# A change to a kernel

A Trainium2 kernel in Tile for eight cores. Each change is traced through the code before it is run; then its result is given, and at the end why.

## The inputs

From the reference program:

~~~python
D_MODEL = 1024
BATCH = 1
SEQ = 1024
DEPTH = 1
GRID_W = 64
HEAD_DIM = 64
NA_HEADS = 4
NA_ROWS_MAX = 8
NA_COLS = 16
SWA_Q_HEADS = 8
SWA_KV_HEADS = 2
SWA_WINDOW = 128
SWA_BLOCK = 128
POOL_WINDOWS = (2, 4, 8, 16)
POOL_GROUP_DIM = 64
D_A = NA_HEADS * HEAD_DIM
D_B = SWA_Q_HEADS * HEAD_DIM
D_BKV = SWA_KV_HEADS * HEAD_DIM
D_C = len(POOL_WINDOWS) * POOL_GROUP_DIM
D_MIX = D_A + D_B + D_C
D_IN = 3 * D_A + D_B + 2 * D_BKV + D_C
N_GROUPS = 4
EXPERTS_PER_GROUP = 8
N_EXPERTS = N_GROUPS * EXPERTS_PER_GROUP
TOP_K_INNER = 2
D_EXPERT = 256
RMS_EPS = 1e-6
kernel_name = 'hybrid_natten_swa_pool_hmoe_encoder'
_drawn_inputs = setup_float32
def setup_float32(seed: int = 0) -> dict:
    key = jax.random.key(0)
    ks = jax.random.split(key, 17)
    n = jax.random.normal
    f32 = jnp.float32
    return {
        'x': n(ks[0], (BATCH, SEQ, D_MODEL), f32),
        'norm1_g': 1.0 + 0.05 * n(ks[1], (DEPTH, D_MODEL), f32),
        'w_in': n(ks[2], (DEPTH, D_MODEL, D_IN), f32) * D_MODEL ** -0.5,
        'nat_bias': 0.2 * n(ks[3], (DEPTH, NA_HEADS, 2 * NA_ROWS_MAX - 1, 2 * NA_COLS - 1), f32),
        'swa_sink': n(ks[4], (DEPTH, SWA_Q_HEADS), f32),
        'pool_w': n(ks[5], (DEPTH, len(POOL_WINDOWS), POOL_GROUP_DIM, POOL_GROUP_DIM), f32) * POOL_GROUP_DIM ** -0.5,
        'pool_scale': 1.0 + 0.1 * n(ks[6], (DEPTH, D_C), f32),
        'w_out': n(ks[7], (DEPTH, D_MIX, D_MODEL), f32) * D_MIX ** -0.5,
        'norm2_g': 1.0 + 0.05 * n(ks[8], (DEPTH, D_MODEL), f32),
        'router_g_w': n(ks[9], (DEPTH, D_MODEL, N_GROUPS), f32) * D_MODEL ** -0.5,
        'router_g_b': 0.01 * n(ks[10], (DEPTH, N_GROUPS), f32),
        'router_e_w': n(ks[11], (DEPTH, D_MODEL, N_EXPERTS), f32) * D_MODEL ** -0.5,
        'router_e_b': 0.01 * n(ks[12], (DEPTH, N_EXPERTS), f32),
        'expert_w_gate': n(ks[13], (DEPTH, N_EXPERTS, D_MODEL, D_EXPERT), f32) * D_MODEL ** -0.5,
        'expert_w_up': n(ks[14], (DEPTH, N_EXPERTS, D_MODEL, D_EXPERT), f32) * D_MODEL ** -0.5,
        'expert_w_down': n(ks[15], (DEPTH, N_EXPERTS, D_EXPERT, D_MODEL), f32) * D_EXPERT ** -0.5,
        'final_g': 1.0 + 0.05 * n(ks[16], (D_MODEL,), f32),
    }
def setup_float32(seed=0):
    import zlib
    import numpy as np
    out = dict(_drawn_inputs(seed))
    spreads = {}
    factors = {'swa_sink': 2.83, 'router_g_b': 3.567, 'router_e_b': 5.039}
    for name, (base, spread) in spreads.items():
        noise = np.random.default_rng([zlib.crc32(name.encode()), seed]).standard_normal(out[name].shape)
        drawn = base * np.exp(spread * noise) if base else spread * noise
        out[name] = __import__('jax').numpy.asarray(drawn.astype(out[name].dtype))
    for name, factor in factors.items():
        out[name] = (out[name] * factor).astype(out[name].dtype)
    return out
def setup_inputs():
    return {k: jnp.asarray(v).astype(jnp.bfloat16) for k, v in setup_float32(0).items()}
~~~

## The kernel

This version passes the check below. Parts that the changes do not touch are left out, as marked.

~~~python
import contextlib
import numpy as np
import concourse.bass as bass
from concourse import mybir
from concourse.libnrt import PhysicalAddress, get_dma_mask_from_physical, logical_to_physical_core_id
F32 = mybir.dt.float32
BF = mybir.dt.bfloat16
U32 = mybir.dt.uint32
ALU = mybir.AluOpType
ACT = mybir.ActivationFunctionType
AX = mybir.AxisListType
NEG = -1.0e30
C = 22
H2 = C // 2
G8 = [list(range(8))]
def input_shard_spec():
    return {}
def _bf16(a):
    import ml_dtypes
    return np.ascontiguousarray(a.astype(ml_dtypes.bfloat16))
def _tables():
    absd = np.full((8, 128, 384), 1.0e30, np.float32)
    nam = np.full((8, 2, 64, 74), NEG, np.float32)
    pa = np.zeros((8, 128, 4, 128), np.float32)
    pe = np.zeros((8, 128, 4, 128), np.float32)
    cs = np.clip(np.arange(64) - 8, 0, 48)
    for c in range(8):
        bs = min(max(c - 1, 0), 5)
        bn = min(max(c - 2, 0), 3)
        q = c * 128 + np.arange(128)[:, None]
        k = bs * 128 + np.arange(384)[None, :]
        d = np.abs(k - q)
        absd[c] = np.where(d <= 128, d, 1.0e30)
        for col in range(64):
            nam[c, :, col, cs[col] : cs[col] + 16] = 0.0
        for i in range(2):
            rs = min(max(2 * c + i - 4, 0), 8)
            for y in range(10):
                if rs <= 2 * bn + y < rs + 8:
                    nam[c, i, :, 64 + y] = 0.0
        for g, w in enumerate((2, 4, 8, 16)):
            for t in range(128):
                T = c * 128 + t
                lo, hi = max(T - w // 2, 0), min(T + w // 2, 1024)
                inv = 1.0 / (hi - lo)
                for s in range(lo, hi):
                    if c * 128 <= s < c * 128 + 128:
                        pa[c, s - c * 128, g, t] += inv
                    else:
                        o = s % 128
                        pe[c, 16 * (s // 128) + (o if o < 8 else o - 112), g, t] += inv
                pa[c, t, g, t] -= 1.0
    return absd, nam.reshape(8, 128, 74), pa.reshape(8, 128, 512), np.concatenate([pe[..., 0:8], pe[..., 120:128]], axis=3).reshape(8, 128, 64)
def kernel(tc, ins, outs):
    nc = tc.nc
    V, S, P, T, Y = nc.vector, nc.scalar, nc.gpsimd, nc.tensor, nc.sync
    x, out = ins["x"][0], outs[0][0]
    absd_h, nam_h, pa_h, pe_h = _tables()
    absd_d = nc.inline_tensor(_bf16(absd_h), name="absd")
    nam_d = nc.inline_tensor(_bf16(nam_h), name="nam")
    pa_d = nc.inline_tensor(_bf16(pa_h), name="pa")
    pe_d = nc.inline_tensor(_bf16(pe_h), name="pe")
    eye = np.eye(128, dtype=np.float32)
    edge = np.concatenate([eye[:, 0:8], eye[:, 120:128]], axis=1)
    tri_d = nc.inline_tensor(_bf16(np.concatenate([np.triu(np.ones((128, 128), np.float32)), edge], axis=1)), name="tri")
    cst = np.concatenate([eye, np.tile(np.arange(1, C + 1, dtype=np.float32), (128, 1)), np.tile(np.arange(8, dtype=np.float32), (128, 1))], axis=1)
    cst_d = nc.inline_tensor(np.ascontiguousarray(cst), name="cst")
    scr = nc.dram_tensor("biasrows", [4, 21, 64], BF)
    w_in, w_out = ins["w_in"][0], ins["w_out"][0]
# ... lines 70 to 74 left out
    ):
        def pA(shape, dt=F32, name="pA"):
            return ps.tile(shape, dt, name=name, tag="A", bufs=4)
        def pT(shape, dt=F32, name="pT"):
            return ps.tile(shape, dt, name=name, tag="T", bufs=2)
        def pO(shape, dt=F32, name="pO"):
            return ps.tile(shape, dt, name=name, tag="O", bufs=2)
        def sb(shape, dt, name, tag=None):
            return cp.tile(shape, dt, name=name, tag=tag or name)
        def wload(q, t, c0, n, lo=0, hi=8):
            return q.dma_start(
                out=t[:, lo:hi], in_=w_in[128 * lo : 128 * hi, c0 : c0 + n].rearrange("(c p) n -> p c n", p=128)
            )
        def after(dma, earlier, kind=mybir.DependencyClass.Sync):
            tc.add_manual_dep(dma.ins, earlier.ins.name, mybir.DependencyInfo(kind, mybir.DependencyReason.DATA))
        with tc.manual_schedule():
            kvb = sb([128, 256], BF, "kvb")
            kva = sb([128, 512], BF, "kva_own")
            kvb_all = sb([128, 8, 256], BF, "kvb_all")
            kva_all = sb([128, 8, 512], BF, "kva_all")
            ue_all = sb([128, 256], BF, "ue_all")
            oT = sb([128, 8, 128], BF, "oT")
            exchange = contextlib.ExitStack()
            with tc.sbuf_pool(name="none", bufs=1):
                cc = exchange.enter_context(tc.collective(replica_groups=G8, shared_outs=[kvb_all[:], kva_all[:], ue_all[:]], sems=3))
                NOSYNC = mybir.DependencyClass.NoSync
# ... lines 101 to 132 left out
                zero = sb([128, 512], BF, "zero")
# ... lines 134 to 148 left out
                idb = sb([128, 128], BF, "idb")
# ... lines 150 to 157 left out
                def rstd_of(parts, n, name):
                    m = sb([n, 1], F32, name + "m")
                    if len(parts) == 1:
                        P.tensor_scalar(out=m[:], in0=parts[0], scalar1=1e-6, scalar2=None, op0=ALU.add)
                    else:
                        P.tensor_scalar(out=m[:], in0=parts[0], scalar1=parts[1], scalar2=1e-6, op0=ALU.add, op1=ALU.add)
                    r = sb([n, 1], F32, name)
                    P.tensor_tensor(out=r[:], in0=m[:], in1=nhalf[0:n], op=ALU.pow)
                    return r
# ... lines 167 to 171 left out
                xTr = sb([128, 8, 128], BF, "xTr")
# ... lines 173 to 194 left out
                inc = cc.remote_dma_broadcast_einops(kvb_all[:], kvb[:], remote_sem=cc.sems[0], repeat="R p f -> S p R f")
                cc.wait_inc(cc.sems[0], inc, acquire=[kvb_all[:]])
                wqb_1 = wload(Y, wqb[:, 1], 1024, 256)
                after(wqb_1, kvb_k)
# ... lines 199 to 205 left out
                def swa_bias(heads):
                    for h in heads:
                        V.tensor_scalar(out=bias_s[:, h], in0=absd[:], scalar1=-(2.0 ** -(h + 1)), scalar2=None, op0=ALU.mult)
# ... lines 209 to 227 left out
                def natten_v():
                    vpa = pO([128, 256], name="vpa")
                    for k in range(8):
                        T.matmul(vpa[:], lhsT=hT[:, k], rhs=wkva[:, 1, k], start=k == 0, stop=k == 7)
                    return vpa
                def natten_send(vpa):
                    evac.append(S.activation(out=kva[:, 256:512], in_=vpa[:], func=ACT.Copy, scale=rs1[:]))
                    inc = cc.remote_dma_broadcast_einops(kva_all[:], kva[:], remote_sem=cc.sems[1], repeat="R p f -> S p R f")
                    cc.wait_inc(cc.sems[1], inc, acquire=[kva_all[:]])
                    third = [wload(Y, wqa, 0, 256)]
                    d0 = 9 - ((pid >= 1) + (pid >= 2) + (pid >= 6) + (pid >= 7)) * 2
# ... lines 239 to 242 left out
                    for one in third:
                        for e in evac:
                            after(one, e)
                def natten_q():
                    qpa = pA([128, 2, 128], name="qpa")
                    for m in range(2):
                        for k in range(8):
                            T.matmul(qpa[:, m], lhsT=wqa[:, k, 128 * m : 128 * m + 128], rhs=hT[:, k], start=k == 0, stop=k == 7)
                    for half in range(2):
                        r = slice(64 * half, 64 * half + 64)
                        o = qn[r].rearrange("p (m t) f -> p t m f", t=2)[:, half]
                        V.scalar_tensor_tensor(out=o, in0=qpa[r], scalar=0.125, in1=rb[r].unsqueeze(1).broadcast_to([64, 2, 128]), op0=ALU.mult, op1=ALU.mult)
                kna = sb([128, 5, 512], BF, "kna")
                btr = sb([128, 4, 640], BF, "btr")
                later = []
                def late(out_, in_):
                    later.append(Y.dma_start(out=out_, in_=in_))
                tri = sb([128, 144], BF, "tri")
                pa = sb([128, 4, 128], BF, "pa")
                pet = sb([128, 4, 16], BF, "pet")
                pw = sb([64, 4, 64], BF, "pw")
                wr = sb([128, 8, 36], BF, "wr")
                wo = sb([128, 8, 1024], BF, "wo")
# ... lines 266 to 269 left out
                gf = sb([128, 1024], BF, "gf")
                def w_out_load(hh):
                    late(wo[:, 2 * hh : 2 * hh + 2], w_out[256 * hh : 256 * hh + 256].rearrange("(c p) n -> p c n", p=128))
                def loads():
                    late(tri[:], tri_d[:, :])
                    late(wcu[:], w_in[:, 1536:1792].rearrange("(c p) n -> p c n", p=128))
                    late(grow[8:16], ins["norm2_g"][0].rearrange("(c p) -> c p", p=128))
                    late(grow[16:18], ins["pool_scale"][0].rearrange("(c p) -> c p", p=128))
                    late(pa[:], pa_d[bass.ds(pid, 1)].rearrange("o p f -> p (o f)"))
                    late(pet[:], pe_d[bass.ds(pid, 1)].rearrange("o p f -> p (o f)"))
                    late(pw[:], ins["pool_w"][0].rearrange("g a b -> a g b"))
                    n = len(later)
                    for hh in (1, 2, 3, 0):
                        w_out_load(hh)
                    late(wr[:, :, 0:4], ins["router_g_w"][0].rearrange("(c p) n -> p c n", p=128))
                    late(wr[:, :, 4:36], ins["router_e_w"][0].rearrange("(c p) n -> p c n", p=128))
                    late(rb_[:, 0:4], bass.AP(ins["router_g_b"][0:1, :].tensor, 0, [[0, 128], [1, 4]]))
                    late(rb_[:, 4:36], bass.AP(ins["router_e_b"][0:1, :].tensor, 0, [[0, 128], [1, 32]]))
                    for e in range(4):
                        late(wg[e][:], eg[bass.ds(pid + 8 * e, 1)].rearrange("o (c p) n -> p (o c) n", p=128))
                        late(wu[e][:], eu[bass.ds(pid + 8 * e, 1)].rearrange("o (c p) n -> p (o c) n", p=128))
                        late(wd[e][:], ed[bass.ds(pid + 8 * e, 1)].rearrange("o (c p) n -> p (o c) n", p=128))
                    late(gf[:], bass.AP(ins["final_g"][:].tensor, 0, [[0, 128], [1, 1024]]))
                    for i, one in enumerate(later):
                        if i >= n:
                            after(one, later[i - 2])
                    return later[-7]
                uo = sb([128, 256], BF, "uo")
                ue = sb([16, 256], BF, "ue")
                dT = sb([64, 4, 128], BF, "dT")
                gcol = sb([128, 18], F32, "gcol")
                g2f, pscf = gcol[:, 8:16], gcol[:, 16:18]
                def pool_u():
                    up = pO([128, 256], name="up")
                    for k in range(8):
                        T.matmul(up[:], lhsT=hT[:, k], rhs=wcu[:, k], start=k == 0, stop=k == 7)
                    S.activation(out=uo[:], in_=up[:], func=ACT.Copy, scale=rs1[:])
                def pool_edges():
                    uep = pT([16, 256], name="uep")
                    T.matmul(uep[:], lhsT=tri[:, 128:144], rhs=uo[:], start=True, stop=True)
                    ue_ready = S.copy(out=ue[:], in_=uep[:])
                    inc = cc.remote_dma_broadcast_einops(ue_all[:], ue[:], remote_sem=cc.sems[2], repeat="R p f -> S (R p) f")
                    cc.wait_inc(cc.sems[2], inc, acquire=[ue_all[:]])
                pool = {}
                def pool_d():
                    dp = pA([64, 4, 128], name="dp")
                    for g in range(4):
                        gs = slice(64 * g, 64 * g + 64)
                        T.matmul(dp[:, g], lhsT=uo[:, gs], rhs=pa[:, g], start=True, stop=False)
                        T.matmul(dp[:, g, 0:8], lhsT=ue_all[:, gs], rhs=pet[:, g, 0:8], start=False, stop=False)
                        T.matmul(dp[:, g, 120:128], lhsT=ue_all[:, gs], rhs=pet[:, g, 8:16], start=False, stop=True)
                    pool["dp"] = dp
                def pool_out():
                    ocp = pA([128, 2, 128], name="ocp")
                    for g in range(4):
                        T.matmul(ocp[64 * (g % 2) : 64 * (g % 2) + 64, g // 2], lhsT=pw[:, g], rhs=dT[:, g], start=True, stop=True)
                    V.tensor_tensor(out=oT[:, 6:8], in0=ocp[:], in1=pscf.unsqueeze(2).broadcast_to([128, 2, 128]), op=ALU.mult)
                nm = sb([128, 16], F32, "nm")
                den = sb([128, 12], F32, "den")
                rden = sb([128, 12], F32, "rden")
                es = sb([128, 8], F32, "es")
                osb = sb([128, 768], BF, "osb")
                probs, outp = {}, {}
                def scores_s(pair):
                    pr = wk.tile([128, 768], BF, name="pr", tag="pr", bufs=4)
                    probs[pair] = pr
                    sps = []
                    for i in range(2):
                        sp = pA([128, 384], name="sp")
                        T.matmul(sp[:], lhsT=qs[:, 2 * pair + i], rhs=ksw[:, :, 0:128], start=True, stop=True)
                        sps.append(sp)
                    for i in range(2):
                        h = 2 * pair + i
                        sneg = wk.tile([128, 640], F32, name="sneg", tag="sneg", bufs=3)
                        m = nm[:, 4 + h : 5 + h]
                        V.tensor_tensor_reduce(out=sneg[:, 0:384], in0=sps[i][:], in1=bias_s[:, h], scale=-1.0, scalar=nsink[:, h : h + 1], op0=ALU.add, op1=ALU.min, accum_out=m)
                        S.activation(out=pr[:, 384 * i : 384 * i + 384], in_=sneg[:, 0:384], func=ACT.Exp, scale=-1.0, bias=m, accum_out=den[:, 4 + h : 5 + h])
                scn = {}
                def scores_n(h):
                    kc = 128 * (h // 2)
                    spa = pA([128, 384], name="spa")
                    spb = pA([128, 256], name="spb")
                    for sp, lo, n in ((spa, 0, 3), (spb, 3, 2)):
                        T.matmul(sp[:], lhsT=idb[:], rhs=btr[:, h, 128 * lo : 128 * (lo + n)].rearrange("p (a b) -> p a b", b=64)[:, :, ::-1], start=True, stop=False)
                        T.matmul(sp[:], lhsT=qn[:, h], rhs=kna[:, lo : lo + n, kc : kc + 128], start=False, stop=True)
                    sneg = wk.tile([128, 640], F32, name="sneg", tag="sneg", bufs=3)
                    scn[h] = spa, spb, sneg
                def softmax_n(h, part):
                    spa, spb, sneg = scn[h]
                    if part == 0:
                        V.tensor_tensor_reduce(out=sneg[:, 0:384], in0=spa[:], in1=namf[:, 0:384], scale=-1.0, scalar=3.0e38, op0=ALU.add, op1=ALU.min, accum_out=nm[:, 12 + h : 13 + h])
                    else:
                        V.tensor_tensor_reduce(out=sneg[:, 384:640], in0=spb[:], in1=namf[:, 384:640], scale=-1.0, scalar=nm[:, 12 + h : 13 + h], op0=ALU.add, op1=ALU.min, accum_out=nm[:, h : h + 1])
                        pr = wk.tile([128, 768], BF, name="pr", tag="pr", bufs=4)
                        probs[4 + h] = pr
                        S.activation(out=pr[:, 0:640], in_=sneg[:], func=ACT.Exp, scale=-1.0, bias=nm[:, h : h + 1], accum_out=den[:, h : h + 1])
                def turned(pair):
                    ptp = pT([128, 6, 128], BF, "ptp")
                    for b in range(6 if pair < 4 else 5):
                        T.transpose(ptp[:, b], probs[pair][:, 128 * b : 128 * b + 128], idb[:])
                    return ptp
                def evacuated(ptp, nblk, on_act):
                    pt = wk.tile([128, 6, 128], BF, name="pt", tag="pt", bufs=2)
                    if on_act:
                        S.copy(out=pt[:, 0:nblk], in_=ptp[:, 0:nblk])
                    else:
                        V.tensor_copy(out=pt[:, 0:nblk], in_=ptp[:, 0:nblk])
                    return pt
                def values_s(pair, pt):
                    if pair == 0:
                        outp["s"] = pO([128, 8, 64], name="op_s")
                    for i in range(2):
                        h = 2 * pair + i
                        for b in range(3):
                            T.matmul(outp["s"][:, h], lhsT=pt[:, 3 * i + b], rhs=ksw[:, b, 128 + 64 * (h // 4) : 192 + 64 * (h // 4)], start=b == 0, stop=b == 2)
                def values_n(h, pt):
                    if h == 0:
                        outp["n"] = pO([128, 4, 64], name="op_n")
                    for b in range(5):
                        T.matmul(outp["n"][:, h], lhsT=pt[:, b], rhs=kna[:, b, 256 + 64 * h : 320 + 64 * h], start=b == 0, stop=b == 4)
                def normalized(o, lo, n):
                    V.tensor_tensor(out=osb[:, 64 * lo : 64 * (lo + n)].rearrange("p (a b) -> p a b", b=64), in0=o[:], in1=rden[:, lo : lo + n].unsqueeze(2).broadcast_to([128, n, 64]), op=ALU.mult)
                def transposed_out(lo, n):
# ... lines 393 to 397 left out
                def project(n, ks):
                    if n not in dl:
                        dl[n] = (pO, pA)[n]([128, 512], name="dl")
                    for k in ks:
                        T.matmul(dl[n][:], lhsT=oT[:, k], rhs=wo[:, k, 512 * n : 512 * n + 512], start=k == 2, stop=k == 1)
# ... lines 403 to 414 left out
                swa_q(1)
                t0 = turned(0)
                scores_s(2)
                t1 = turned(1)
                scores_s(3)
                p0 = evacuated(t0, 6, False)
                values_s(0, p0)
                t2 = turned(2)
                p1 = evacuated(t1, 6, False)
                values_s(1, p1)
                t3 = turned(3)
                V.tensor_copy(out=kna[:, :, 0:256], in_=kva_all[:, bass.ds(bn, 5), 0:256])
                ppid = P.partition_id()
                pbn = (ppid >= 3) + (ppid >= 4) + (ppid >= 5)
                P.tensor_copy(out=kna[:, :, 256:512], in_=kva_all[:, bass.ds(pbn, 5), 256:512])
                V.tensor_tensor(out=es[:], in0=nm[:, 4:12], in1=sinkf[:], op=ALU.add)
                p2 = evacuated(t2, 6, True)
                values_s(2, p2)
                p3 = evacuated(t3, 6, True)
                S.activation(out=es[:], in_=es[:], func=ACT.Exp)
                natten_q()
                values_s(3, p3)
                scores_n(0)
                softmax_n(0, 0)
                V.tensor_tensor(out=den[:, 4:12], in0=den[:, 4:12], in1=es[:], op=ALU.add)
                softmax_n(0, 1)
                V.reciprocal(out=rden[:, 4:12], in_=den[:, 4:12])
                scores_n(1)
                softmax_n(1, 0)
                normalized(outp["s"], 4, 8)
                softmax_n(1, 1)
                pool_u()
                ts = pT([128, 4, 128], BF, "otp")
                for m in range(4):
                    T.transpose(ts[:, m], osb[:, 256 + 128 * m : 384 + 128 * m], idb[:])
                t0 = turned(4)
                V.tensor_copy(out=oT[:, 2:6], in_=ts[:])
                pool_edges()
                exchange.close()
                scores_n(2)
                softmax_n(2, 0)
                softmax_n(2, 1)
                p0 = evacuated(t0, 5, True)
                values_n(0, p0)
                t1 = turned(5)
                scores_n(3)
                softmax_n(3, 0)
                gtp = pT([128, 18], BF, "gtp")
                T.transpose(gtp[:], grow[:], idb[0:18, 0:18])
                V.tensor_copy(out=gcol[:], in_=gtp[:])
                softmax_n(3, 1)
                p1 = evacuated(t1, 5, False)
                values_n(1, p1)
                t2 = turned(6)
                p2 = evacuated(t2, 5, False)
                project(0, (2, 3, 4, 5))
                values_n(2, p2)
                t3 = turned(7)
                pool_d()
                S.copy(out=dT[:], in_=pool["dp"][:])
                p3 = evacuated(t3, 5, False)
                values_n(3, p3)
                V.reciprocal(out=rden[:, 0:4], in_=den[:, 0:4])
                normalized(outp["n"], 0, 4)
                pool_out()
                project(1, (2, 3, 4, 5))
# ... lines 481 to 488 left out
            whl = sb([128, 8, 72], BF, "whl")
            P.tensor_tensor(out=wrf[:], in0=wr[:], in1=g2f.unsqueeze(2).broadcast_to([128, 8, 36]), op=ALU.mult)
            P.tensor_copy(out=whl[:, :, 0:36], in_=wrf[:])
            P.tensor_tensor(out=whl[:, :, 36:72], in0=wrf[:], in1=whl[:, :, 0:36], op=ALU.subtract)
            x2 = sb([128, 1024], F32, "x2")
            dlb = sb([128, 1024], BF, "dlb")
            ss2 = sb([128, 2], F32, "ss2")
            dTt = sb([128, 8, 128], BF, "dTt")
            dtp = [pT([128, 4, 128], BF, "dtp") for _ in range(2)]
            for n in range(2):
                cols = slice(512 * n, 512 * n + 512)
                V.tensor_tensor(out=x2[:, cols], in0=dl[n][:], in1=xo[:, cols], op=ALU.add)
                S.activation(out=junk[:, 0:512], in_=x2[:, cols], func=ACT.Square, scale=1.0 / 32.0, accum_out=ss2[:, n : n + 1])
                V.tensor_copy(out=dlb[:, cols], in_=dl[n][:])
                for k in range(4):
                    T.transpose(dtp[n][:, k], dlb[:, 512 * n + 128 * k : 512 * n + 128 * k + 128], idb[:])
                if n == 0:
                    S.copy(out=dTt[:, 0:4], in_=dtp[0][:])
            def awake(n):
                idle = pO([128, 512], name="idle")
                for i in range(n):
                    T.matmul(idle[:], lhsT=zero[:, 0:128], rhs=zero[:], start=True, stop=True)
            lgp = pA([128, 36], name="lgp")
            for j in range(2):
                for k in range(8):
                    T.matmul(lgp[:], lhsT=xTr[:, k], rhs=whl[:, k, 36 * j : 36 * j + 36], start=(j == 0 and k == 0), stop=False)
            V.tensor_copy(out=dTt[:, 4:8], in_=dtp[1][:])
            rs2 = rstd_of([ss2[:, 0:1], ss2[:, 1:2]], 128, "rs2")
            for k in range(8):
                for j in range(2):
                    T.matmul(lgp[:], lhsT=dTt[:, k], rhs=whl[:, k, 36 * j : 36 * j + 36], start=False, stop=(j == 1 and k == 7))
            h2 = sb([128, 1024], BF, "h2")
            S.activation(out=h2[:], in_=x2[:], func=ACT.Copy, scale=rs2[:])
# ... lines 522 to 528 left out
            lm = sb([128, 32], F32, "lm")
            V.tensor_tensor(out=lm[:].rearrange("p (a b) -> p a b", a=4), in0=lg[:, 4:36].rearrange("p (a b) -> p a b", a=4), in1=pen[:].unsqueeze(2).broadcast_to([128, 4, 8]), op=ALU.add)
            em = sb([128, 8], F32, "em")
            V.max(out=em[:], in_=lm[:])
            Mb = sb([128, 32], BF, "Mb")
            V.tensor_scalar(out=Mb[:], in0=lm[:], scalar1=em[:, 1:2], scalar2=None, op0=ALU.is_ge)
            awake(5)
            posp = pT([128, 32], name="posp")
            T.matmul(posp[:], lhsT=tri[:, 0:128], rhs=Mb[:], start=True, stop=True)
            novp = pT([1, 32], name="novp")
            T.matmul(novp[:], lhsT=onesb[:], rhs=Mb[:], start=True, stop=True)
            pos = sb([128, 32], F32, "pos")
            V.tensor_tensor(out=pos[:], in0=posp[:], in1=Mb[:], op=ALU.mult)
            ngm = sb([128, 1], F32, "ngm")
            S.mul(ngm[:], gm[:, 0:1], -1.0)
# ... lines 544 to 548 left out
            eex = sb([128, 32], F32, "eex")
            S.activation(out=eex[:], in_=lm[:], func=ACT.Exp, bias=nem[:])
            D = sb([128, 32, C], BF, "D")
            def onehot(j):
                V.tensor_tensor(
                    out=D[:, 8 * j : 8 * j + 8], in0=pos[:, 8 * j : 8 * j + 8].unsqueeze(2).broadcast_to([128, 8, C]),
                    in1=iotaC.unsqueeze(1).broadcast_to([128, 8, C]), op=ALU.is_equal,
                )
            onehot(0)
            onehot(1)
            last = None
            incs = []
            for j in range(4):
                for i in range(8):
                    k = i // 2 + 4 * (i % 2)
                    gp = pA([128, 8, C], name="gp")
                    T.matmul(gp[:], lhsT=h2[:, 128 * k : 128 * k + 128], rhs=D[:, 8 * j : 8 * j + 8], start=True, stop=True)
                    if i % 2:
                        last = S.activation(out=xg_s[:, j, :, k - 4], in_=gp[:], func=ACT.Copy, scale=g2f[:, k : k + 1])
                    else:
                        V.tensor_scalar(out=xg_v[:, j, :, k], in0=gp[:], scalar1=g2f[:, k : k + 1], scalar2=None, op0=ALU.mult)
                incs.append(sum(cc.remote_dma_broadcast_einops(
                    xr_all[:, j, h].rearrange("p s k c -> p s (k c)"), xg[:, j].rearrange("p s k c -> p s (k c)"),
                    remote_sem=cc.sems[j], rearrange="R p S f -> S p R f",
                ) for h, xg in enumerate((xg_v, xg_s))))
                if j < 2:
                    onehot(j + 2)
                if j == 0:
                    novf = sb([1, 1], F32, "novf")
                    V.tensor_reduce(out=novf[:], in_=novp[:], axis=AX.X, op=ALU.max)
                    nov = sb([1, 1], U32, "nov")
                    V.tensor_copy(out=nov[:], in_=novf[:])
            for j in range(4):
                cc.wait_inc(cc.sems[j], incs[j], acquire=[xr_all[:, j]])
            exchange.close()
            after(held, last)
            M = 8 * H2
# ... lines 586 to 588 left out
            def gate_up(j):
                gps = pA([128, 2, 2, 8, H2], name="gps")[:]
                ups = pA([128, 2, 2, 8, H2], name="ups")[:]
                for ps_, w in ((gps, wg[j]), (ups, wu[j])):
                    for m in range(2):
                        for k in range(8):
                            T.matmul(ps_[:, m], lhsT=w[:, k, 128 * m : 128 * m + 128], rhs=xr_all[:, j, k // 4, :, k % 4].rearrange("p s (h a) -> p h s a", h=2), start=k == 0, stop=k == 7)
                sg = wk.tile([128, 2, 2, 8, H2], F32, name="sg", tag="sneg", bufs=3)
                S.activation(out=sg[:], in_=gps, func=ACT.Silu)
                hx[j] = wk.tile([128, 2, 2, 8, H2], BF, name="hx", tag="hx")
                fl = "p m h s c -> p (m h s c)"
                V.tensor_tensor(out=hx[j][:].rearrange(fl), in0=sg[:].rearrange(fl), in1=ups.rearrange(fl), op=ALU.mult)
            gate_up(0)
            gate_up(1)
            ew = sb([128, 32], F32, "ew")
            esum = sb([128, 1], F32, "esum")
            V.tensor_tensor_reduce(out=ew[:], in0=eex[:], in1=Mb[:], scale=1.0, scalar=0.0, op0=ALU.mult, op1=ALU.add, accum_out=esum[:])
            wden = sb([128, 1], F32, "wden")
            V.tensor_tensor(out=wden[:], in0=esum[:], in1=gsum[:], op=ALU.mult)
            V.reciprocal(out=wden[:], in_=wden[:])
            W32 = sb([128, 32], F32, "W32")
            V.tensor_scalar(out=W32[:], in0=ew[:], scalar1=wden[:], scalar2=None, op0=ALU.mult)
            novr = nc.values_load(nov[:], min_val=0, max_val=128)
            fb = sb([128, 8192], BF, "fb", "wo")
            with tc.If(novr > C):
                wov = sb([128, 32], F32, "wov")
                V.tensor_scalar(out=wov[:], in0=pos[:], scalar1=C + 0.5, scalar2=None, op0=ALU.is_ge)
                V.tensor_tensor(out=wov[:], in0=wov[:], in1=W32[:], op=ALU.mult)
                fw = [fb[:, 2048 * i : 2048 * i + 2048] for i in range(3)]
                fh = fb[:, 6144:7168].rearrange("p (a b) -> p a b", a=8)
# ... lines 619 to 624 left out
                with tc.For_i(0, 32, 1) as e:
# ... lines 626 to 632 left out
                    fsg = wk.tile([128, 256], F32, name="fsg", tag="sneg", bufs=3)
# ... lines 634 to 639 left out
                    fwc = wk.tile([128, 1], F32, name="fwc", tag="fwc")
                    V.tensor_copy(out=fwc[:], in_=wov[:, bass.ds(e, 1)])
                    wt = fw[2].rearrange("p (a b) -> p a b", a=2)
                    for n in range(2):
                        fy = pO([128, 512], name="fy")
                        xn = x2[:, 512 * n : 512 * n + 512]
                        for i in range(2):
                            T.matmul(fy[:], lhsT=fat[:, i], rhs=wt[:, i, 512 * n : 512 * n + 512], start=i == 0, stop=i == 1)
                        V.scalar_tensor_tensor(out=xn, in0=fy[:], scalar=fwc[:], in1=xn, op0=ALU.mult, op1=ALU.add)
            DW = sb([128, 4, 2, 8, H2], BF, "DW")
            for j in range(4):
                V.tensor_tensor(
                    out=DW[:, j].rearrange("p h s a -> p s h a"), in0=D[:, 8 * j : 8 * j + 8].rearrange("p s (h a) -> p s h a", h=2),
                    in1=W32[:, 8 * j : 8 * j + 8].unsqueeze(2).unsqueeze(3).broadcast_to([128, 8, 2, H2]),
                    op=ALU.mult,
                )
            WT = sb([8 * H2, 8, 128], BF, "WT")
            wtp = pT([8 * H2, 8, 128], BF, "wtp")
            for j in range(4):
                for hh in range(2):
                    T.transpose(wtp[:, 2 * j + hh], DW[:, j, hh], idb[:])
            V.tensor_copy(out=WT[:], in_=wtp[:])
            x2h = sb([128, 2, 1024], BF, "x2h", "kna")
            P.tensor_copy(out=x2h[:, 0], in_=x2[:])
            P.tensor_tensor(out=x2h[:, 1], in0=x2[:], in1=x2h[:, 0], op=ALU.subtract)
            fin = sb([128, 8, 1024], BF, "fin", "wo")
            P.memset(fin[:, 1:8].rearrange("p a b -> p (a b)").bitcast(F32), 0.0)
            with tc.collective(replica_groups=G8, shared_outs=[y[:] for y in yr], sems=4) as cc:
                def down(j):
                    for hh in range(2):
# ... lines 670 to 683 left out
                for j in range(4):
                    cc.wait_inc(cc.sems[j], incs[j], acquire=[yr[j][:]])
            mo = [pA([128, 512], name="mo") for _ in range(2)]
            for n in range(2):
# ... lines 688 to 698 left out
            for n in range(2):
                V.tensor_tensor(out=x3[:, 512 * n : 512 * n + 512], in0=mo[n][:], in1=gf[:, 512 * n : 512 * n + 512], op=ALU.mult)
            rs3 = rstd_of([ss3[:, 0:1], ss3[:, 1:2]], 128, "rs3")
            of = sb([128, 1024], BF, "of", "bias_s")
            V.tensor_scalar(out=of[:, 0:512], in0=x3[:, 0:512], scalar1=rs3[:], scalar2=None, op0=ALU.mult)
            S.activation(out=of[:, 512:1024], in_=x3[:, 512:1024], func=ACT.Copy, scale=rs3[:])
            Y.dma_start(out=out[0:128, :], in_=of[:])
            with tc.collective(replica_groups=G8, shared_outs=[fin[:]], sems=3) as cc:
                cut = {0: slice(0, 512), 1: slice(512, 1024)}
                for arm in tc.SwitchCoreId([mybir.EngineType.Pool], n=128):
                    rank = arm.logical % 8
                    top = logical_to_physical_core_id(arm.logical - rank, 0)
                    if rank:
                        pa_ = PhysicalAddress.from_phys(top)
                        for half in range(2):
                            cc.remote_dma(fin[:, rank, cut[half]], of[:, cut[half]], remote_sem=cc.sems[0 if rank < 4 else 1 + half], pid=pa_.pnc, routing_id=pa_.rid, dma_engine_mask=get_dma_mask_from_physical(arm.pa.phys, top))
                    else:
                        cc.wait_entry_barrier(synchronizes=[fin[:, 1:8]])
                        for i in range(3):
                            total = 0
                            for r in (range(1, 4), range(4, 8))[i > 0]:
                                src = logical_to_physical_core_id(arm.logical + r, 0)
                                total += (2 if i == 0 else 1) * bin(get_dma_mask_from_physical(src, top)).count("1")
                            cc.wait_inc(cc.sems[i], total, acquire=[fin[:, 1:4] if i == 0 else fin[:, 4:8, cut[i - 1]]])
            Y.dma_start(out=out[128:512, :].rearrange("(r p) f -> p r f", r=3), in_=fin[:, 1:4])
            for half in range(2):
                Y.dma_start(out=out[512:1024, cut[half]].rearrange("(r p) f -> p r f", r=4), in_=fin[:, 4:8, cut[half]])
~~~

## The check

Each version is built for the chip and then run in the instruction-level simulator with its race detector on. The run must end, and the outputs must be finite and agree with the reference within bounds. A version can fail by a data race, a semaphore race, a deadlock, NaN or inf, wrong values, a read of memory that it has not written, or a refusal by the build. The simulator fills memory that was never written with NaN and refuses most reads of bytes that still belong to an earlier tile. Tile gives a tile its slot at its first write; tiles of one tag take their slots in the order in which the code first writes them, while other ready work may be reordered; a deadlock over slots is found when the kernel is built.

## Change 1, to the kernel above

~~~diff
--- before.py
+++ after.py
@@ -12,6 +12,7 @@
 NEG = -1.0e30
 C = 22
 H2 = C // 2
+PIECES = 4
 G8 = [list(range(8))]
 def input_shard_spec():
     return {}
@@ -58,8 +59,7 @@
     absd_h, nam_h, pa_h, pe_h = _tables()
     absd_d = nc.inline_tensor(_bf16(absd_h), name="absd")
     nam_d = nc.inline_tensor(_bf16(nam_h), name="nam")
-    pa_d = nc.inline_tensor(_bf16(pa_h), name="pa")
-    pe_d = nc.inline_tensor(_bf16(pe_h), name="pe")
+    pa_d = nc.inline_tensor(_bf16(np.concatenate([pa_h, pe_h], axis=2)), name="pa")
     eye = np.eye(128, dtype=np.float32)
     edge = np.concatenate([eye[:, 0:8], eye[:, 120:128]], axis=1)
     tri_d = nc.inline_tensor(_bf16(np.concatenate([np.triu(np.ones((128, 128), np.float32)), edge], axis=1)), name="tri")
@@ -88,6 +88,9 @@
         def after(dma, earlier, kind=mybir.DependencyClass.Sync):
             tc.add_manual_dep(dma.ins, earlier.ins.name, mybir.DependencyInfo(kind, mybir.DependencyReason.DATA))
         with tc.manual_schedule():
+            def awake(n, tile):
+                for i in range(n):
+                    T.matmul(tile, lhsT=zero[:, 0:128], rhs=zero[:, 0 : tile.shape[-1]], start=True, stop=True)
             kvb = sb([128, 256], BF, "kvb")
             kva = sb([128, 512], BF, "kva_own")
             kvb_all = sb([128, 8, 256], BF, "kvb_all")
@@ -258,8 +261,9 @@
                 def late(out_, in_):
                     later.append(Y.dma_start(out=out_, in_=in_))
                 tri = sb([128, 144], BF, "tri")
-                pa = sb([128, 4, 128], BF, "pa")
-                pet = sb([128, 4, 16], BF, "pet")
+                pat = sb([128, 576], BF, "pat")
+                pa = pat[:, 0:512].rearrange("p (a b) -> p a b", a=4)
+                pet = pat[:, 512:576].rearrange("p (a b) -> p a b", a=4)
                 pw = sb([64, 4, 64], BF, "pw")
                 wr = sb([128, 8, 36], BF, "wr")
                 wo = sb([128, 8, 1024], BF, "wo")
@@ -275,8 +279,7 @@
                     late(wcu[:], w_in[:, 1536:1792].rearrange("(c p) n -> p c n", p=128))
                     late(grow[8:16], ins["norm2_g"][0].rearrange("(c p) -> c p", p=128))
                     late(grow[16:18], ins["pool_scale"][0].rearrange("(c p) -> c p", p=128))
-                    late(pa[:], pa_d[bass.ds(pid, 1)].rearrange("o p f -> p (o f)"))
-                    late(pet[:], pe_d[bass.ds(pid, 1)].rearrange("o p f -> p (o f)"))
+                    late(pat[:], pa_d[bass.ds(pid, 1)].rearrange("o p f -> p (o f)"))
                     late(pw[:], ins["pool_w"][0].rearrange("g a b -> a g b"))
                     n = len(later)
                     for hh in (1, 2, 3, 0):
@@ -291,7 +294,7 @@
                         late(wd[e][:], ed[bass.ds(pid + 8 * e, 1)].rearrange("o (c p) n -> p (o c) n", p=128))
                     late(gf[:], bass.AP(ins["final_g"][:].tensor, 0, [[0, 128], [1, 1024]]))
                     for i, one in enumerate(later):
-                        if i >= n:
+                        if n + 2 <= i < len(later) - 6:
                             after(one, later[i - 2])
                     return later[-7]
                 uo = sb([128, 256], BF, "uo")
@@ -305,7 +308,7 @@
                         T.matmul(up[:], lhsT=hT[:, k], rhs=wcu[:, k], start=k == 0, stop=k == 7)
                     S.activation(out=uo[:], in_=up[:], func=ACT.Copy, scale=rs1[:])
                 def pool_edges():
-                    uep = pT([16, 256], name="uep")
+                    uep = pO([16, 256], name="uep")
                     T.matmul(uep[:], lhsT=tri[:, 128:144], rhs=uo[:], start=True, stop=True)
                     ue_ready = S.copy(out=ue[:], in_=uep[:])
                     inc = cc.remote_dma_broadcast_einops(ue_all[:], ue[:], remote_sem=cc.sems[2], repeat="R p f -> S (R p) f")
@@ -418,61 +421,63 @@
                 t1 = turned(1)
                 scores_s(3)
                 p0 = evacuated(t0, 6, False)
-                values_s(0, p0)
-                t2 = turned(2)
                 p1 = evacuated(t1, 6, False)
-                values_s(1, p1)
-                t3 = turned(3)
                 V.tensor_copy(out=kna[:, :, 0:256], in_=kva_all[:, bass.ds(bn, 5), 0:256])
                 ppid = P.partition_id()
                 pbn = (ppid >= 3) + (ppid >= 4) + (ppid >= 5)
                 P.tensor_copy(out=kna[:, :, 256:512], in_=kva_all[:, bass.ds(pbn, 5), 256:512])
+                natten_q()
+                values_s(0, p0)
+                t2 = turned(2)
+                values_s(1, p1)
+                t3 = turned(3)
                 V.tensor_tensor(out=es[:], in0=nm[:, 4:12], in1=sinkf[:], op=ALU.add)
                 p2 = evacuated(t2, 6, True)
-                values_s(2, p2)
                 p3 = evacuated(t3, 6, True)
                 S.activation(out=es[:], in_=es[:], func=ACT.Exp)
-                natten_q()
+                scores_n(0)
+                scores_n(1)
+                softmax_n(0, 0)
+                softmax_n(1, 0)
+                softmax_n(0, 1)
+                values_s(2, p2)
                 values_s(3, p3)
-                scores_n(0)
-                softmax_n(0, 0)
-                V.tensor_tensor(out=den[:, 4:12], in0=den[:, 4:12], in1=es[:], op=ALU.add)
-                softmax_n(0, 1)
-                V.reciprocal(out=rden[:, 4:12], in_=den[:, 4:12])
-                scores_n(1)
-                softmax_n(1, 0)
-                normalized(outp["s"], 4, 8)
                 softmax_n(1, 1)
                 pool_u()
+                V.tensor_tensor(out=den[:, 4:12], in0=den[:, 4:12], in1=es[:], op=ALU.add)
+                scores_n(2)
+                V.reciprocal(out=rden[:, 4:12], in_=den[:, 4:12])
+                softmax_n(2, 0)
+                t0 = turned(4)
+                normalized(outp["s"], 4, 8)
+                p0 = evacuated(t0, 5, True)
+                pool_edges()
+                exchange.close()
+                softmax_n(2, 1)
+                scores_n(3)
+                softmax_n(3, 0)
+                t1 = turned(5)
+                values_n(0, p0)
+                softmax_n(3, 1)
+                p1 = evacuated(t1, 5, False)
                 ts = pT([128, 4, 128], BF, "otp")
                 for m in range(4):
                     T.transpose(ts[:, m], osb[:, 256 + 128 * m : 384 + 128 * m], idb[:])
-                t0 = turned(4)
                 V.tensor_copy(out=oT[:, 2:6], in_=ts[:])
-                pool_edges()
-                exchange.close()
-                scores_n(2)
-                softmax_n(2, 0)
-                softmax_n(2, 1)
-                p0 = evacuated(t0, 5, True)
-                values_n(0, p0)
-                t1 = turned(5)
-                scores_n(3)
-                softmax_n(3, 0)
+                t2 = turned(6)
+                values_n(1, p1)
+                p2 = evacuated(t2, 5, False)
                 gtp = pT([128, 18], BF, "gtp")
                 T.transpose(gtp[:], grow[:], idb[0:18, 0:18])
                 V.tensor_copy(out=gcol[:], in_=gtp[:])
-                softmax_n(3, 1)
-                p1 = evacuated(t1, 5, False)
-                values_n(1, p1)
-                t2 = turned(6)
-                p2 = evacuated(t2, 5, False)
+                dl[0] = pO([128, 512], name="dl")
+                awake(2, dl[0][:])
+                t3 = turned(7)
+                pool_d()
+                p3 = evacuated(t3, 5, False)
+                S.copy(out=dT[:], in_=pool["dp"][:])
                 project(0, (2, 3, 4, 5))
                 values_n(2, p2)
-                t3 = turned(7)
-                pool_d()
-                S.copy(out=dT[:], in_=pool["dp"][:])
-                p3 = evacuated(t3, 5, False)
                 values_n(3, p3)
                 V.reciprocal(out=rden[:, 0:4], in_=den[:, 0:4])
                 normalized(outp["n"], 0, 4)
@@ -495,6 +500,10 @@
             ss2 = sb([128, 2], F32, "ss2")
             dTt = sb([128, 8, 128], BF, "dTt")
             dtp = [pT([128, 4, 128], BF, "dtp") for _ in range(2)]
+            lgp = pA([128, 36], name="lgp")
+            for j in range(2):
+                for k in range(8):
+                    T.matmul(lgp[:], lhsT=xTr[:, k], rhs=whl[:, k, 36 * j : 36 * j + 36], start=(j == 0 and k == 0), stop=False)
             for n in range(2):
                 cols = slice(512 * n, 512 * n + 512)
                 V.tensor_tensor(out=x2[:, cols], in0=dl[n][:], in1=xo[:, cols], op=ALU.add)
@@ -504,14 +513,6 @@
                     T.transpose(dtp[n][:, k], dlb[:, 512 * n + 128 * k : 512 * n + 128 * k + 128], idb[:])
                 if n == 0:
                     S.copy(out=dTt[:, 0:4], in_=dtp[0][:])
-            def awake(n):
-                idle = pO([128, 512], name="idle")
-                for i in range(n):
-                    T.matmul(idle[:], lhsT=zero[:, 0:128], rhs=zero[:], start=True, stop=True)
-            lgp = pA([128, 36], name="lgp")
-            for j in range(2):
-                for k in range(8):
-                    T.matmul(lgp[:], lhsT=xTr[:, k], rhs=whl[:, k, 36 * j : 36 * j + 36], start=(j == 0 and k == 0), stop=False)
             V.tensor_copy(out=dTt[:, 4:8], in_=dtp[1][:])
             rs2 = rstd_of([ss2[:, 0:1], ss2[:, 1:2]], 128, "rs2")
             for k in range(8):
@@ -532,7 +533,8 @@
             V.max(out=em[:], in_=lm[:])
             Mb = sb([128, 32], BF, "Mb")
             V.tensor_scalar(out=Mb[:], in0=lm[:], scalar1=em[:, 1:2], scalar2=None, op0=ALU.is_ge)
-            awake(5)
+            idle = pO([128, 512], name="idle")
+            awake(4, idle[:])
             posp = pT([128, 32], name="posp")
             T.matmul(posp[:], lhsT=tri[:, 0:128], rhs=Mb[:], start=True, stop=True)
             novp = pT([1, 32], name="novp")
@@ -549,19 +551,21 @@
             eex = sb([128, 32], F32, "eex")
             S.activation(out=eex[:], in_=lm[:], func=ACT.Exp, bias=nem[:])
             D = sb([128, 32, C], BF, "D")
-            def onehot(j):
-                V.tensor_tensor(
+            def onehot(j, eng):
+                eng.tensor_tensor(
                     out=D[:, 8 * j : 8 * j + 8], in0=pos[:, 8 * j : 8 * j + 8].unsqueeze(2).broadcast_to([128, 8, C]),
                     in1=iotaC.unsqueeze(1).broadcast_to([128, 8, C]), op=ALU.is_equal,
                 )
-            onehot(0)
-            onehot(1)
+            onehot(0, V)
+            onehot(1, V)
+            onehot(2, P)
+            onehot(3, P)
             last = None
             incs = []
             for j in range(4):
                 for i in range(8):
                     k = i // 2 + 4 * (i % 2)
-                    gp = pA([128, 8, C], name="gp")
+                    gp = (pA, pT, pA, pO)[i % 4]([128, 8, C], name="gp")
                     T.matmul(gp[:], lhsT=h2[:, 128 * k : 128 * k + 128], rhs=D[:, 8 * j : 8 * j + 8], start=True, stop=True)
                     if i % 2:
                         last = S.activation(out=xg_s[:, j, :, k - 4], in_=gp[:], func=ACT.Copy, scale=g2f[:, k : k + 1])
@@ -571,13 +575,9 @@
                     xr_all[:, j, h].rearrange("p s k c -> p s (k c)"), xg[:, j].rearrange("p s k c -> p s (k c)"),
                     remote_sem=cc.sems[j], rearrange="R p S f -> S p R f",
                 ) for h, xg in enumerate((xg_v, xg_s))))
-                if j < 2:
-                    onehot(j + 2)
                 if j == 0:
-                    novf = sb([1, 1], F32, "novf")
-                    V.tensor_reduce(out=novf[:], in_=novp[:], axis=AX.X, op=ALU.max)
                     nov = sb([1, 1], U32, "nov")
-                    V.tensor_copy(out=nov[:], in_=novf[:])
+                    V.tensor_reduce(out=nov[:], in_=novp[:], axis=AX.X, op=ALU.max)
             for j in range(4):
                 cc.wait_inc(cc.sems[j], incs[j], acquire=[xr_all[:, j]])
             exchange.close()
@@ -598,8 +598,6 @@
                 hx[j] = wk.tile([128, 2, 2, 8, H2], BF, name="hx", tag="hx")
                 fl = "p m h s c -> p (m h s c)"
                 V.tensor_tensor(out=hx[j][:].rearrange(fl), in0=sg[:].rearrange(fl), in1=ups.rearrange(fl), op=ALU.mult)
-            gate_up(0)
-            gate_up(1)
             ew = sb([128, 32], F32, "ew")
             esum = sb([128, 1], F32, "esum")
             V.tensor_tensor_reduce(out=ew[:], in0=eex[:], in1=Mb[:], scale=1.0, scalar=0.0, op0=ALU.mult, op1=ALU.add, accum_out=esum[:])
@@ -608,6 +606,21 @@
             V.reciprocal(out=wden[:], in_=wden[:])
             W32 = sb([128, 32], F32, "W32")
             V.tensor_scalar(out=W32[:], in0=ew[:], scalar1=wden[:], scalar2=None, op0=ALU.mult)
+            DW = sb([128, 4, 2, 8, H2], BF, "DW")
+            for j in range(4):
+                V.tensor_tensor(
+                    out=DW[:, j].rearrange("p h s a -> p s h a"), in0=D[:, 8 * j : 8 * j + 8].rearrange("p s (h a) -> p s h a", h=2),
+                    in1=W32[:, 8 * j : 8 * j + 8].unsqueeze(2).unsqueeze(3).broadcast_to([128, 8, 2, H2]),
+                    op=ALU.mult,
+                )
+            gate_up(0)
+            WT = sb([8 * H2, 8, 128], BF, "WT")
+            wtp = pT([8 * H2, 8, 128], BF, "wtp")
+            for j in range(4):
+                for hh in range(2):
+                    T.transpose(wtp[:, 2 * j + hh], DW[:, j, hh], idb[:])
+            V.tensor_copy(out=WT[:], in_=wtp[:])
+            gate_up(1)
             novr = nc.values_load(nov[:], min_val=0, max_val=128)
             fb = sb([128, 8192], BF, "fb", "wo")
             with tc.If(novr > C):
@@ -646,19 +659,6 @@
                         for i in range(2):
                             T.matmul(fy[:], lhsT=fat[:, i], rhs=wt[:, i, 512 * n : 512 * n + 512], start=i == 0, stop=i == 1)
                         V.scalar_tensor_tensor(out=xn, in0=fy[:], scalar=fwc[:], in1=xn, op0=ALU.mult, op1=ALU.add)
-            DW = sb([128, 4, 2, 8, H2], BF, "DW")
-            for j in range(4):
-                V.tensor_tensor(
-                    out=DW[:, j].rearrange("p h s a -> p s h a"), in0=D[:, 8 * j : 8 * j + 8].rearrange("p s (h a) -> p s h a", h=2),
-                    in1=W32[:, 8 * j : 8 * j + 8].unsqueeze(2).unsqueeze(3).broadcast_to([128, 8, 2, H2]),
-                    op=ALU.mult,
-                )
-            WT = sb([8 * H2, 8, 128], BF, "WT")
-            wtp = pT([8 * H2, 8, 128], BF, "wtp")
-            for j in range(4):
-                for hh in range(2):
-                    T.transpose(wtp[:, 2 * j + hh], DW[:, j, hh], idb[:])
-            V.tensor_copy(out=WT[:], in_=wtp[:])
             x2h = sb([128, 2, 1024], BF, "x2h", "kna")
             P.tensor_copy(out=x2h[:, 0], in_=x2[:])
             P.tensor_tensor(out=x2h[:, 1], in0=x2[:], in1=x2h[:, 0], op=ALU.subtract)
@@ -703,23 +703,22 @@
             V.tensor_scalar(out=of[:, 0:512], in0=x3[:, 0:512], scalar1=rs3[:], scalar2=None, op0=ALU.mult)
             S.activation(out=of[:, 512:1024], in_=x3[:, 512:1024], func=ACT.Copy, scale=rs3[:])
             Y.dma_start(out=out[0:128, :], in_=of[:])
-            with tc.collective(replica_groups=G8, shared_outs=[fin[:]], sems=3) as cc:
-                cut = {0: slice(0, 512), 1: slice(512, 1024)}
+            with tc.collective(replica_groups=G8, shared_outs=[fin[:]], sems=PIECES) as cc:
+                cut = [slice(1024 // PIECES * i, 1024 // PIECES * (i + 1)) for i in range(PIECES)]
                 for arm in tc.SwitchCoreId([mybir.EngineType.Pool], n=128):
                     rank = arm.logical % 8
                     top = logical_to_physical_core_id(arm.logical - rank, 0)
                     if rank:
                         pa_ = PhysicalAddress.from_phys(top)
-                        for half in range(2):
-                            cc.remote_dma(fin[:, rank, cut[half]], of[:, cut[half]], remote_sem=cc.sems[0 if rank < 4 else 1 + half], pid=pa_.pnc, routing_id=pa_.rid, dma_engine_mask=get_dma_mask_from_physical(arm.pa.phys, top))
+                        for i in range(PIECES):
+                            cc.remote_dma(fin[:, rank, cut[i]], of[:, cut[i]], remote_sem=cc.sems[i], pid=pa_.pnc, routing_id=pa_.rid, dma_engine_mask=get_dma_mask_from_physical(arm.pa.phys, top))
                     else:
                         cc.wait_entry_barrier(synchronizes=[fin[:, 1:8]])
-                        for i in range(3):
-                            total = 0
-                            for r in (range(1, 4), range(4, 8))[i > 0]:
-                                src = logical_to_physical_core_id(arm.logical + r, 0)
-                                total += (2 if i == 0 else 1) * bin(get_dma_mask_from_physical(src, top)).count("1")
-                            cc.wait_inc(cc.sems[i], total, acquire=[fin[:, 1:4] if i == 0 else fin[:, 4:8, cut[i - 1]]])
-            Y.dma_start(out=out[128:512, :].rearrange("(r p) f -> p r f", r=3), in_=fin[:, 1:4])
-            for half in range(2):
-                Y.dma_start(out=out[512:1024, cut[half]].rearrange("(r p) f -> p r f", r=4), in_=fin[:, 4:8, cut[half]])
+                        total = 0
+                        for r in range(1, 8):
+                            src = logical_to_physical_core_id(arm.logical + r, 0)
+                            total += bin(get_dma_mask_from_physical(src, top)).count("1")
+                        for i in range(PIECES):
+                            cc.wait_inc(cc.sems[i], total, acquire=[fin[:, 1:8, cut[i]]])
+            for i in range(PIECES):
+                Y.dma_start(out=out[128:1024, cut[i]].rearrange("(r p) f -> p r f", r=7), in_=fin[:, 1:8, cut[i]])
~~~

### Trace

1. The hunks, in diff order.
 - Constant `PIECES = 4`.
 - `pa_d` becomes one DRAM table of `pa_h` and `pe_h` joined on axis 2; `pe_d` goes.
 - `awake(n, tile)` is defined early and reads `zero`.
 - SBUF tile `pat` [128,576] replaces `pa` and `pet`, which become views; two `late` loads become one.
 - The chain of `after` covers `n + 2 <= i < len(later) - 6`.
 - `uep` moves from tag T to tag O.
 - The attention body is reordered (tags A, T, O, pr, sneg, pt), and `dl[0]` is allocated early and written by `awake`.
 - The `lgp` matmuls move above the `x2` loop.
 - `idle` becomes a plain O tile with 4 matmuls.
 - `onehot(2)` and `onehot(3)` go to GpSimd.
 - `gp` rotates over A, T, A, O.
 - `nov` is reduced straight to U32.
 - `DW`, `WT` and `wtp` move ahead of `tc.If`.
 - The last collective uses four column pieces and four semaphores.

2. Table join. `pa_h` is [8,128,512] and `pe_h` is [8,128,64], giving [8,128,576]. `pat[:, 0:512]` splits to [4,128] and `pat[:, 512:576]` to [4,16]; both sources were flattened in that order. `pool_d` reads `pa[:, g]`, `pet[:, g, 0:8]` and `pet[:, g, 8:16]`, all written by the one load. Bytes: 1024 + 128 = 1152 as before.

3. Load chain. From index n come 4 `wo` loads, 2 `wr`, 2 `rb_`, 12 expert loads and `gf`: 21 in all. Chained indices are n+2 to n+14, and `later[-7]` is n+14, the `wg[2]` load. Does dropping the last six edges let a load overwrite something live? All are on the Y queue behind n+14, and they write tiles whose readers are tracked; `gate_up(2)`, `gate_up(3)` and the `gf` multiply still depend on them. The edges carried pacing, not data. Nothing printed needs one of the six before `last`, on which `after(held, last)` waits, so that wait gains no cycle.

4. Tag T in the attention part, two slots. First writes: turned(0), (1), (2), (3), (4), (5), `otp`, (6), `gtp`, (7).
 - (2) and (3) follow the p0 and p1 evacuations.
 - (4) and (5) follow the ScalarE evacuations p2 and p3.
 - `otp` follows `p0 = evacuated(t0, 5, True)`.
 - (6) follows p1, `gtp` follows the `oT[:, 2:6]` copy, and (7) follows p2.
 Every release precedes its successor, even under strict rotation.

5. Tag O, two slots. `op_s` at `values_s(0, p0)`, `up` at `pool_u`, `uep` in `pool_edges`, `op_n` at `values_n(0, p0)`, then `dl[0]` at `awake(2, dl[0][:])`. `normalized(outp["s"], 4, 8)` precedes `uep`. `up` is released by the activation in `pool_u`, before `op_n`. `uep` is released by its `S.copy`, before `dl[0]`. No third tile is live.

6. Tag A, four slots. `qpa` is read inside `natten_q`. `scores_n(0)` and `scores_n(1)` then fill all four. Does `scores_n(2)` wait on a later reader? `softmax_n(0,0)`, `(1,0)`, `(0,1)` and `(1,1)` are all written before it. `scores_n(3)` needs two more slots, free since those same reads. `dp` comes after `softmax_n(3,1)`. No cycle.

7. SBUF rings.
 - pr, 4 slots: probs 4 to 7 replace 0 to 3, each already turned.
 - sneg, 3 slots: the tiles of heads 0 and 1 are live together; head 3 follows head 0's Exp.
 - pt, 2 slots: p2 and p3 of the window part follow `values_s(0, p0)` and `values_s(1, p1)`. Head 0's copy follows `values_s(2, p2)`. Head 2's follows `values_n(0, p0)`, and head 3's follows `values_n(1, p1)`.

8. Data order. `den += es` follows the Exp of `es`; the reciprocal and then `normalized` follow; the `otp` transposes read `osb` after that. `kna` is written before `scores_n(0)`. `natten_q` needs `wqa`, loaded in `natten_send`, which is partly left out and whose call must precede the `kva_all` readers. `gcol` is filled before `pool_out`.

9. Does `awake` corrupt `dl[0]`? It writes zeros with start and stop. `project(0, (2, 3, 4, 5))` uses `start=k == 2`, and the Trainium skill says a first matmul clears the bank's bits and overwrites. `dl[0]` is present, so the `n not in dl` branch is skipped. `zero` is [128,512], matching width 512. An old one-argument `awake` call in a left-out line would break; none is printed.

10. `lgp` early. `whl` is finished by GpSimd just above, from `wr` and `g2f`, neither of which needs later PE work. `dl[1]` and `lgp` hold two A slots. The group stays open while `dtp` transposes write T banks. Clearing is per bank × quadrant, so `lgp` keeps its bits.

11. `onehot` on GpSimd. `pos`, `iotaC` and `D` are SBUF, so the ban on PSUM for GpSimd is respected. Values are 0 and 1. Matmuls for j=2 and j=3 read the slices GpSimd writes, a tracked dependency; each core handles its own partitions. The Trainium skill does not state whether `is_equal` is refused there.

12. `gp` over tags. i=0,2,4,6 use A; 1,5 use T; 3,7 use O. At j=0, T holds `posp` (read by `pos`) and `novp`, whose reader `V.tensor_reduce` comes only after i=7. First T use, i=1: `posp`'s slot. Second, i=5: would it wait for `novp`, a reader later than i=5? Slots come from a free pool, and the i=1 tile is released by its ScalarE activation, so i=5 takes that slot. Under fixed rotation it would be a cycle: VectorE reaches the reduce only after reading i=6, which PE issues after i=5. The described allocation closes it, leaving some doubt. From j=1 `novp` is free. O slots hold only released `dl[0]`, `op_n` and `idle`. Each `gp` is 704 bytes, under a bank.

13. `nov` as U32. Max over fp32 integers up to 128 converts exactly on write; the datapath is fp32. Max is a selection, so low precision loses nothing, though a builder dtype check is a small risk. The output is SBUF, with one PSUM input.

14. `DW` and `WT` early. `W32` and all of `D` precede `DW`. VectorE does `DW`, then the `gate_up(0)` multiply, then the `WT` copy, while PE does `gate_up(0)`, the transposes and `gate_up(1)`: no crossing. `wtp` is 2048 bytes, one bank. Two `gate_up` calls use four A tiles. The printed `If` body changes `x2` and `wov`, not `D` or `W32`, so the values hold.

15. Final pieces. `cut[i]` is 256 columns: 0:256, 256:512, 512:768, 768:1024. Each rank 1 to 7 sends one DMA per piece to `cc.sems[i]`; root expects the sum of seven mask counts once per semaphore. Sender and waiter count alike, with no sharing between pieces. Output rows 128:1024 are 7 × 128, matching `fin[:, 1:8, cut[i]]`. Four semaphores were already requested by the preceding collective.

16. Weighing. Slot orders, semaphore totals, shapes and flags all close. The riskiest new access is the i=5 `gp` in tag T while `novp` is unread, closed by the release at `last = S.activation(out=xg_s[:, j, :, k - 4], in_=gp[:], ...)`. Lesser doubts are the U32 reduce and GpSimd `is_equal`. The forecast is a pass.

Verdict before the run: it passes the check (chance of passing: 77 in 100).

### Result

The version was refused by the build.

~~~text
AssertionError: tensor_tensor on nc.gpsimd: is_equal with in0 dt.float32, in1 dt.float32 and out dt.bfloat16 has no Pool-engine datapath: with a floating-point out the Pool engine runs only pow, or add, subtract and mult on floating-point inputs (neuron-cc: NCC_IBIR766 "the Pool engine only supports pow/add/subtract/mult for float TensorTensor", or NCC_IXCG966 / NCC_IXCG083 when in0 is a 32- or 64-bit integer); use nc.vector.tensor_tensor
~~~

## Trying a fix

The message refuses a `tensor_tensor` on `nc.gpsimd` with `is_equal`, both inputs float32 and the output bfloat16: with a floating-point output, Pool runs only pow, or add, subtract and mult on floating-point inputs. The call is `onehot(2, P)`: `pos` is F32, `iotaC` is likely a view of the F32 constants, and `D` is BF. The change added the `eng` argument and passed `P` for slices 2 and 3; step 11 left that comparison as a doubt. `onehot(3, P)` has the same dtypes and would be refused next. The other printed Pool `tensor_tensor` calls use pow, mult and subtract. A repair can compare on VectorE, as slices 0 and 1 do. Changing the two calls keeps all four slices ahead of the `gp` loop.

~~~diff
--- before.py
+++ after.py
@@ -559,6 +559,6 @@
             onehot(0, V)
             onehot(1, V)
-            onehot(2, P)
-            onehot(3, P)
+            onehot(2, V)
+            onehot(3, V)
             last = None
             incs = []
~~~

VectorE already accepts this comparison with these dtypes for slices 0 and 1, so the refusal closes. The two calls need only `pos` and `iotaC`, precede every `gp` read, and add no tile or slot, so they bring no new cycle. What the refusal may have hidden is the U32 `tensor_reduce`, the `gp` at i=5 taking a T slot while `novp` is unread, and the four-piece exchange. Each closes on paper, so a pass is likely. Chance of passing: 77 in 100.

The patched version passed the check.

The pass confirms that the comparison was the refused part, and no second fault showed; the patched version was not run on a chip. The patch cures the fault for the check. It gives up the move of slices 2 and 3 to GpSimd, so VectorE now builds all four. They could also stay in the `gp` loop, as before the change. The type of `iotaC` rested on a left-out line, but the message gives it as float32. The run tested no other hunk alone.

## Why change 1 failed

The deciding rule comes from the build's own message: which operations a Pool `tensor_tensor` may run depends on the input and output types, and a comparison with a floating-point output is outside the list. Before the change every slice was written through `V.tensor_tensor`, so the Pool rule was never asked.

On a chip. The build refuses this version, so no program exists and nothing reaches a chip.

The trace in hindsight. Step 11 went wrong. It checked that the operands lie in SBUF and that the dependencies are tracked, left open whether the comparison is accepted, and let it through; step 16 ranked it a lesser doubt below the `gp` slots. Legal memory does not make a legal instruction. The printed code held a warning: `rstd_of` uses `ALU.pow` on Pool and the `wrf` and `whl` lines use `mult` and `subtract`, while each printed `is_ge` or `is_equal` in the kernel before the change runs on `V`. That pattern was not proof; the message states the rule itself.

Step 7 left out one release: head 1's `pt` copy follows `values_s(3, p3)`. The slot conclusion stands. Step 12 names three tiles for the two O slots, which hold at most two of them; all three are released, so its conclusion stands too. Step 3 asked only about the last six dropped edges; the hunk also drops the two at indices n and n+1. The `novp` doubt of step 12 and the U32 reduce of step 13 lie in lines that the patched version keeps, and that version passed.

To carry over. When a change moves a `tensor_tensor` to GpSimd, check the operation together with the input and output dtypes, not only the memory: with a floating-point output the build accepts only pow, or add, subtract and mult on floating-point inputs, so a comparison such as `is_equal` with such an output belongs on VectorE.
